# A change to a kernel

A Trainium2 kernel in raw Bass. Each change is traced through the code before it is run; then its result is given, and at the end why.

## The inputs

From the reference program:

~~~python
D_MODEL = 1024
BATCH = 1
SEQ = 512
DEPTH = 1
PLE_DIM = 256
SGU_WIDTH = D_MODEL
SGU_CHUNK = 128
SGU_GROUPS = 8
SGU_GROUP_WIDTH = SGU_WIDTH // SGU_GROUPS
V_DIM = 128
MLA_HEADS = D_MODEL // V_DIM
QK_NOPE = 128
QK_ROPE = 64
QK_DIM = QK_NOPE + QK_ROPE
Q_LORA = 384
KV_LORA = 256
ROPE_THETA = 10000.0
Q_BLOCK = 128
N_EXPERTS = 64
N_GROUPS = 8
EXPERTS_PER_GROUP = N_EXPERTS // N_GROUPS
TOPK_GROUPS = 4
TOP_K = 8
EXPERT_FF = 256
SHARED_FF = 256
ROUTED_SCALE = 2.5
NORM_EPS = 1e-6
LN_EPS = 1e-5
NEG_INF = -1e30
kernel_name = 'hybrid_sgu_mla_moe_block'
_drawn_inputs = setup_inputs
def setup_inputs(seed: int = 0) -> dict:
    key = jax.random.key(seed)
    ks = iter(jax.random.split(key, 48))
    f32 = jnp.float32
    L = DEPTH
    def nrm(shape, fan_in):
        return jax.random.normal(next(ks), shape, f32) * (fan_in ** -0.5)
    def gain(shape):
        return 1.0 + 0.05 * jax.random.normal(next(ks), shape, f32)
    def small(shape, s):
        return s * jax.random.normal(next(ks), shape, f32)
    in_width = sum(_in_sizes())
    x = jax.random.normal(next(ks), (BATCH, SEQ, D_MODEL), f32)
    p = jax.random.normal(next(ks), (L, BATCH, SEQ, PLE_DIM), f32)
    offsets = jax.random.randint(next(ks), (BATCH, 1), 0, 4096, dtype=jnp.int32)
    positions = offsets + jnp.arange(SEQ, dtype=jnp.int32)[None, :]
    return {
        'x': x,
        'p': p,
        'positions': positions,
        'g_mix': gain((L, D_MODEL)),
        'w_in': nrm((L, D_MODEL, in_width), D_MODEL),
        'sgu_ln_g': gain((L, SGU_WIDTH)),
        'sgu_ln_b': small((L, SGU_WIDTH), 0.02),
        'sgu_w': nrm((L, SGU_GROUPS, SGU_CHUNK, SGU_CHUNK), SGU_CHUNK),
        'sgu_b': small((L, SGU_GROUPS, SGU_CHUNK), 0.02),
        'mla_g_qa': gain((L, Q_LORA)),
        'mla_w_qb': nrm((L, Q_LORA, MLA_HEADS * QK_DIM), Q_LORA),
        'mla_g_kva': gain((L, KV_LORA)),
        'mla_w_kvb': nrm((L, KV_LORA, MLA_HEADS * (QK_NOPE + V_DIM)), KV_LORA),
        'qk_g_q_nope': gain((L, QK_NOPE)),
        'qk_g_k_nope': gain((L, QK_NOPE)),
        'qk_g_q_rope': gain((L, QK_ROPE)),
        'qk_g_k_rope': gain((L, QK_ROPE)),
        'w_o': nrm((L, D_MODEL, D_MODEL), D_MODEL),
        'g_ffn': gain((L, D_MODEL)),
        'w_router': nrm((L, D_MODEL, N_EXPERTS), D_MODEL),
        'b_router': small((L, N_EXPERTS), 0.01),
        'w_exp_gate': nrm((L, N_EXPERTS, D_MODEL, EXPERT_FF), D_MODEL),
        'w_exp_up': nrm((L, N_EXPERTS, D_MODEL, EXPERT_FF), D_MODEL),
        'w_exp_down': nrm((L, N_EXPERTS, EXPERT_FF, D_MODEL), EXPERT_FF),
        'w_sh_gate': nrm((L, D_MODEL, SHARED_FF), D_MODEL),
        'w_sh_up': nrm((L, D_MODEL, SHARED_FF), D_MODEL),
        'w_sh_down': nrm((L, SHARED_FF, D_MODEL), SHARED_FF),
        'g_ple_in': gain((L, D_MODEL)),
        'w_ple_gate': nrm((L, D_MODEL, D_MODEL), D_MODEL),
        'w_ple_proj': nrm((L, PLE_DIM, D_MODEL), PLE_DIM),
        'g_ple_out': gain((L, D_MODEL)),
    }
def setup_inputs(seed=0):
    import zlib
    import numpy as np
    out = dict(_drawn_inputs(seed))
    spreads = {}
    factors = {'qk_g_q_rope': 2.764, 'g_ple_in': 8.0, 'g_ple_out': 2.88}
    for name, (base, spread) in spreads.items():
        noise = np.random.default_rng([zlib.crc32(name.encode()), seed]).standard_normal(out[name].shape)
        drawn = base * np.exp(spread * noise) if base else spread * noise
        out[name] = jnp.asarray(drawn.astype(out[name].dtype))
    for name, factor in factors.items():
        out[name] = (out[name] * factor).astype(out[name].dtype)
    return out
~~~

## The kernel

This version passes the check below. Parts that the changes do not touch are left out, as marked.

~~~python
import concourse.bass as bass
from concourse import mybir
# ... lines 3 to 9 stand in the diff
    SEQ, D = a["x"].shape[1], a["x"].shape[2]
    NT, KD = SEQ // P, D // P
    PLE = a["p"].shape[3]
    G = a["sgu_w"].shape[1]
    QL, KVL = a["mla_w_qb"].shape[1], a["mla_w_kvb"].shape[1]
    NOPE, ROPE = a["qk_g_q_nope"].shape[1], a["qk_g_q_rope"].shape[1]
    H = a["mla_w_qb"].shape[2] // (NOPE + ROPE)
    QK, VD, HR = NOPE + ROPE, P, ROPE // 2
    E = a["w_router"].shape[2]
    FF = a["w_exp_gate"].shape[3]
    NG, TOPG, TOPK = 8, 4, 8
# ... lines 21 to 24 left out
    LAT = QL + KVL + ROPE
    KQ, KKV, KF = QL // P, KVL // P, FF // P
    OFF_U, OFF_V, OFF_LAT, OFF_GA, OFF_GB = 0, D, 2 * D, 2 * D + LAT, 3 * D + LAT
    NA = H * NT
# ... lines 29 to 35 stand in the diff
    y_dram = nc.dram_tensor("expert_rows", (SEQ * TOPK, D), F32, kind="Internal").ap()
    ctx = ExitStack()
# ... lines 38 to 43 stand in the diff
            return t[:, at:at + x * y].rearrange("p (x y) -> p x y", x=x)
        def v3(t, at, x, y, z):
# ... lines 46 to 60 stand in the diff
            base += n
            return base - n
        o_qT = take(H * SEQ)
# ... lines 64 to 78 stand in the diff
        wsp = v2(arena, o_qrT, G, P)
        wspT = v2(arena, o_qrT + G * P, G, P)
        latT = v2(arena, o_latT, KQ + KKV, SEQ)
        lat = v2(arena, o_qc, NT, LAT)
        qc = [v3(arena, o_qc + i * NT * 2 * QK, NT, 2, QK) for i in range(2)]
# ... lines 84 to 88 left out
        kpeT = arena[:, o_kpeT:o_kpeT + SEQ]
# ... lines 90 to 99 left out
        work = sb("work", 3328)
# ... lines 101 to 109 left out
        rt = [v3(work, 2 * D + i * 256, NT, 2, HR) for i in range(2)]
        qrot = v3(work, 0, NT, 2, ROPE)
        kprot = v3(work, 512, NT, 2, ROPE)
        ang = [v2(work, D + i * P, NT, HR) for i in range(6)]
        h3 = [work[:, i * D:(i + 1) * D] for i in range(2)]
# ... lines 115 to 121 stand in the diff
        rank = v2(rank_, 0, E, NT)
        wr = sb("wr", KD * E)
        brt = sb("brt", E)
        sm = sb("small", 208)
        smi = sb("smalli", 8, I32)
        NSMALL = 4
        gidx = [sb(f"gidx{i}", 1, U32) for i in range(4)]
        sidx = [sb(f"sidx{i}", 1, U32) for i in range(2)]
# ... lines 130 to 132 left out
        ROWS = [("positions", NT), ("g_mix", KD), ("g_ple_in", KD), ("sgu_b", G), ("mla_g_qa", KQ),
                ("mla_g_kva", KKV), ("qk_g_q_nope", 1), ("qk_g_k_nope", 1)]
        NROW = sum(n for _, n in ROWS)
        col = {}
        for name, n in ROWS:
            first = sum(len_ for _, len_ in ROWS[:len(col)])
            col[name] = sm[:, first:first + n]
        posf, gmix, gple, bsp = col["positions"], col["g_mix"], col["g_ple_in"], col["sgu_b"]
# ... lines 141 to 144 left out
        st = [sm[:, 44 + 4 * i:48 + 4 * i] for i in range(8)]
        ssl, msl = sm[:, 76:88], sm[:, 88:100]
# ... lines 147 to 157 left out
        rt_M = v2(work, D + 768, NT, E)
        rt_gt = work[:, 0:256].rearrange("p (t g h) -> p t g h", t=NT, g=NG)
        rt_eq = work[:, 256:512].rearrange("p (t g h) -> p t g h", t=NT, g=NG)
        g8 = v3(work, 512, NT, NG, 8)
        gs, gr, gm, t8 = (v2(work, 768 + 32 * i, NT, 8) for i in range(4))
# ... lines 163 to 169 stand in the diff
        ld_x = [sem(f"x_loaded{t}") for t in range(NT)]
        ld_small, ld_pos, ld_wsp, ld_ln = sem("small_loaded"), sem("pos_loaded"), sem("wsp_loaded"), sem("ln_loaded")
        ld_late = sem("late_loaded")
        win_ready = [sem(f"win_ready{i}") for i in range(2)]
        const_pool = sem("const_pool")
        dve_step, pool_step = sem("dve_step"), sem("pool_step")
        rms_sq, rms_ms, rms_rt, rms_x = sem("rms_sq"), sem("rms_ms"), sem("rms_rt"), sem("rms_x")
        tr_done, tr_free = sem("tr_done"), [sem(f"tr_free{i}") for i in range(2)]
# ... lines 178 to 187 stand in the diff
        o_ready, ya_add = sem("o_ready"), sem("ya_add")
        ple_ms, ple_rt, ple_n = sem("ple_ms"), sem("ple_rt"), sem("ple_n")
        h2_n, h2_st, pn_st = sem("h2_n"), sem("h2_stored"), sem("pn_stored")
        rt_logit, rt_score, m_ready = sem("rt_logit"), sem("rt_score"), sem("m_ready")
        rk_done, ks_done, rank_ready, R_ready, nb_ready = sem("rk_done"), sem("ks_done"), sem("rank_ready"), sem("R_ready"), sem("nb_ready")
        sh_gu, sh_silu, sh_a, sh_at, sh_aT, sh_dn, sh_y = (sem(f"sh_{n}") for n in ("gu", "silu", "a", "at", "aT", "dn", "y"))
        held = sem("held")
        xg_zero = sem("xg_zero")
        w_gu = [sem(f"w_gu{r}") for r in range(RING)]
        w_dn = [sem(f"w_dn{r}") for r in range(RING)]
        sel_ready, tab_done, tab_sum, idx_ready = sem("sel_ready"), sem("tab_done"), sem("tab_sum"), sem("idx_ready")
        gath = [sem(f"gathered{i}") for i in range(2)]
        scat = [sem(f"scattered{i}") for i in range(2)]
        xt_done, xta, xtb = sem("xt_done"), sem("xt_evac_a"), sem("xt_evac_b")
        gu_done, silu_done, a_ready, at_done, at_ready = sem("gu_done"), sem("silu_done"), sem("a_ready"), sem("at_done"), sem("at_ready")
        dn_done, yA, yB = sem("dn_done"), sem("y_evac_a"), sem("y_evac_b")
        yt_ld = [sem(f"yt_loaded{t}") for t in range(NT)]
        pn_ld, yt_add, yt_red = sem("pn_loaded"), sem("yt_add"), sem("yt_red")
        f_sq, f_ms, f_rt, f_h3 = sem("f_sq"), sem("f_ms"), sem("f_rt"), sem("f_h3")
        g_done, g_sig, g_x, out_st = sem("g_done"), sem("g_sig"), sem("g_x"), sem("out_stored")
        T_H, T_WSP, T_LAT, T_KPE, T_Q = 0, 2 * NT, 2 * NT + 2, 2 * NT + 2 + KQ + KKV, 2 * NT + 3 + KQ + KKV
        T_K = T_Q + 3 * (H // 2)
        T_M = T_K + H
        T_P = T_M + 2 * NT
        T_H2 = T_P + PLE // P
        T_MT = T_H2 + 2 * NT
        T_H3 = T_MT + 2
# ... lines 215 to 220 stand in the diff
            if w < W_Q:
                return 4 * (w + 1)
            if w < W_KV:
                return P_Q + 4 * (w - W_Q + 1)
# ... lines 225 to 227 left out
        def win_count(w):
            return 16 * (w // 2 + 1) + (16 if w % 2 and w >= W_SHGU else 0)
# ... lines 230 to 239 left out
        def _(sp):
            for t in range(NT):
                sp.dma_start(x[:, t, :], a["x"][0, t * P:(t + 1) * P, :]).then_inc(ld_x[t], 16)
            def free(w):
                if w < W_SHGU:
                    sp.wait_ge(pj_done, last_P(w))
                else:
                    sp.wait_ge(sh_gu if w == W_SHGU else sh_dn, NT)
            def chunk(w, dst, src):
                if w >= 2:
# ... lines 250 to 256 stand in the diff
                      w_in[:, off:off + n].rearrange("(k p) n -> p k n", p=P))
            for c in range(4):
                w = W_Q + c
                chunk(w, v2(win, win_at(w), KQ, 2 * QK),
# ... lines 261 to 287 left out
            for g, name in enumerate(("w_sh_gate", "w_sh_up")):
                at0 = win_at(W_SHGU) + g * KD * FF
                sp.dma_start(win[:, at0:at0 + KD * FF],
                             a[name][0].rearrange("(p k) f -> p (k f)", p=P)).then_inc(win_ready[1], 16)
# ... lines 292 to 327 left out
        def _(pool):
            steps = [0]
            def link(ins):
                steps[0] += 1
                ins.then_inc(pool_step, 1)
                pool.wait_ge(pool_step, steps[0])
# ... lines 334 to 338 left out
            for m in (ident, identb):
                pool.affine_select(out=m[:, :], in_=m[:, :], compare_op=ALU.not_equal, fill=1.0, base=0,
                                   pattern=[[-1, P]], channel_multiplier=1)
            pool.affine_select(out=negmask[:, :], in_=negmask[:, :], compare_op=ALU.is_ge, fill=-BIG, base=0,
                               pattern=[[-1, P]], channel_multiplier=1)
            pool.affine_select(out=tri[:, :], in_=tri[:, :], compare_op=ALU.is_ge, fill=0.0, base=-1,
                               pattern=[[1, P]], channel_multiplier=-1).then_inc(const_pool, 1)
# ... lines 346 to 350 left out
            pool.affine_select(out=wsp, in_=wsp, compare_op=ALU.is_ge, fill=0.0, base=0,
                               pattern=[[0, G], [-1, P]], channel_multiplier=1).then_inc(wsp_m, 1)
# ... lines 353 to 355 left out
            for tab, g in ((tabq, gqr), (tabk, gkr)):
                for i, (trig, half) in enumerate(((ang[4], 0), (ang[5], 1), (ang[4], 1), (ang[5], 0))):
                    gain = g[:, half * HR:(half + 1) * HR].unsqueeze(1).broadcast_to([P, NT, HR])
                    last = pool.tensor_tensor(tab[i], trig, gain, ALU.mult)
            link(last)
            pool.memset(addc[:, 0:1], 4096.0)
            pool.memset(addc[:, 1:2], float(4096 * TOPK))
            pool.iota(pcol, pattern=[[0, 1]], base=0, channel_multiplier=1,
# ... lines 364 to 370 stand in the diff
                    return z.unsqueeze(2).broadcast_to([P, NT, 2, HR]) if len(z.shape) == 3 else z
                t1, t2 = rt
                for d, s1, s2, i1, i2, op in ((dst1, src1, src2, 0, 1, ALU.subtract),
                                              (dst2, src2, src1, 2, 3, ALU.add)):
# ... lines 375 to 382 left out
            rotate(kr[:, :, 0:HR], kr[:, :, HR:ROPE], tabk,
                   kprot[:, :, :, 0:HR], kprot[:, :, :, HR:ROPE], True).then_inc(kp_rot, 1)
            pool.wait_ge(ld_ln, 32)
            for t in range(NT):
# ... lines 387 to 397 stand in the diff
                    pool.wait_ge(kp_rot, 1)
                else:
                    pool.wait_ge(tr_done, step_T(c - 1))
# ... lines 401 to 407 stand in the diff
                dst = ya[:, i, h * VD:(h + 1) * VD]
                pool.tensor_tensor(dst, dst, otmp[n % 2], ALU.add).then_inc(ya_add, 1)
            pool.wait_ge(pn_st, 16 * NT)
            pool.memset(ya_[:, 0:2 * D], 0.0).then_inc(xg_zero, 1)
# ... lines 412 to 414 left out
            pool.wait_ge(xg_zero, 1)
            last_token, last_row = pool.to_reg(SEQ - 1), pool.to_reg(SEQ * TOPK - 1)
            def gather(b, q, j):
                pool.wait_ge(idx_ready, at(b, q, 1, j + 1))
# ... lines 419 to 433 stand in the diff
                    scatter(b, q, j - 1)
                if q is not None or j + 3 < E:
                    gather(b, q, j + 3)
            with pool.Fori(0, n_pass) as b:
# ... lines 438 to 451 left out
        def _(act):
            def small(dst, src):
                act.dma_start(dst, src).then_inc(ld_small, 16)
            act.dma_start(pos_i, a["positions"][0].rearrange("(t p) -> t p", p=P)).then_inc(ld_pos, 16)
            first = NT
            for name, n in ROWS[1:]:
                src = a[name][0] if name == "sgu_b" else a[name][0].rearrange("(k p) -> k p", p=P)
                act.dma_start(rows[first:first + n, :], src).then_inc(ld_pos, 16)
                first += n
            act.dma_start(wsp, a["sgu_w"][0].rearrange("g i j -> i g j")).then_inc(ld_wsp, 16)
            small(gqr[:, :], bc(a["qk_g_q_rope"][0], ROPE))
            small(gkr[:, :], bc(a["qk_g_k_rope"][0], ROPE))
            small(brt[:, :], bc(a["b_router"][0], E))
# ... lines 465 to 512 stand in the diff
                if k < KQ + KKV:
                    gain = gqa[:, k:k + 1] if k < KQ else gkva[:, k - KQ:k - KQ + 1]
                    act.activation(latT[:, k, :], bank[4 + T % 2][:, :], ACT.Copy, scale=gain).then_inc(tr_free[T % 2], 1)
                else:
                    act.activation(kpeT, bank[4 + T % 2][:, :], ACT.Copy).then_inc(tr_free[T % 2], 1)
            for s in range(9):
                if s < 8:
                    for t in range(NT):
                        n = P_Q + 4 * s + t
                        act.wait_ge(pj_done, n + 1)
                        if t == 0:
                            if s >= 1:
                                act.wait_ge(qk_ms, s)
                            if s >= 2:
                                act.wait_ge(tr_done, step_T(s - 2))
                            if s == 0:
                                act.wait_ge(ln_v, NT)
                        b_ = bank[n % 4]
                        if s < 4:
                            src = b_[:, 0:2 * QK].rearrange("p (h d) -> p h d", h=2)
                            act.activation(qc[s % 2][:, t], src, ACT.Copy)
                            act.activation(sqc[:, t], src, ACT.Square).then_inc(pj_free[n % 4], 1)
                        else:
# ... lines 536 to 539 left out
                            act.activation(V[:, t, 2 * c:2 * c + 2, :], src[:, :, NOPE:], ACT.Copy).then_inc(pj_free[n % 4], 1)
                if 1 <= s <= 4:
                    c = s - 1
                    for h in range(2):
                        T = T_Q + 3 * c + h
                        act.wait_ge(tr_done, T + 1)
                        act.activation(qT[:, 2 * c + h, :], bank[4 + T % 2][:, :], ACT.Copy, scale=gqk).then_inc(tr_free[T % 2], 1)
# ... lines 547 to 550 left out
            for s in range(NA + 1):
                if s < NA:
# ... lines 553 to 557 left out
                    act.activation(probs[s % 2][:, 0:W], bank[s % 2][:, 0:W], ACT.Exp, bias=nm[:, s % 4:s % 4 + 1],
                                   accum_out=rs[:, s % 4:s % 4 + 1]).then_inc(exp_done, 1)
# ... lines 560 to 571 left out
            for k in range(PLE // P):
                T = T_P + k
# ... lines 574 to 580 left out
            for n in range(2 * NT):
# ... lines 582 to 585 left out
                b_ = bank[(P_PLE + n) % 4]
# ... lines 587 to 618 left out
            def step(b, q, j):
                free = q is None
# ... lines 621 to 652 left out
            def gate(t):
                for half in range(2):
# ... lines 655 to 657 left out
                    act.activation(gt[:, half * 512:(half + 1) * 512], bank[2 * (t % 2) + half][:, :],
                                   ACT.Sigmoid).then_inc(g_sig, 1)
            for t in range(NT):
                act.wait_ge(yt_red, t + 1)
                if t >= 2:
                    act.wait_ge(tr_done, T_H3 + 2 * (t - 1))
                act.activation(h3[t % 2], x[:, t, :], ACT.Square, accum_out=st[0][:, t:t + 1]).then_inc(f_sq, 1)
                act.wait_ge(f_ms, t + 1)
                act.activation(st[2][:, t:t + 1], st[1][:, t:t + 1], ACT.Sqrt).then_inc(f_rt, 1)
# ... lines 667 to 670 left out
        def _(dve):
            steps = [0]
            def link(ins):
                steps[0] += 1
                ins.then_inc(dve_step, 1)
                dve.wait_ge(dve_step, steps[0])
            def mean(dst, src, n, eps):
                return dve.tensor_scalar(dst, src, 1.0 / n, eps, ALU.mult, ALU.add)
            def rep(z, shape, axis):
                return z.unsqueeze(axis).broadcast_to(shape)
            def half_T(T):
                return bank[4 + T % 2][:, :].rearrange("p (k q) -> p k q", k=4)
            dve.wait_ge(const_pool, 2)
# ... lines 684 to 696 stand in the diff
                dve.wait_ge(rms_rt, t + 1)
                link(dve.reciprocal(st[3][:, t:t + 1], st[2][:, t:t + 1]))
# ... lines 699 to 704 stand in the diff
            C2 = float(np.round((TWO_PI - C1) * 2.0 ** 21) / 2.0 ** 21)
            C3 = float(np.float32(TWO_PI - C1 - C2))
            MAGIC, PI = 12582912.0, 3.1415925
            link(dve.tensor_tensor(ang[0], rep(posf, [P, NT, HR], 2), rep(invf, [P, NT, HR], 1), ALU.mult))
            for dst, shift in ((ang[1], 0.0), (ang[3], 0.25)):
                link(dve.tensor_scalar(ang[2], ang[0], 1.0 / TWO_PI, shift, ALU.mult, ALU.add))
                link(dve.tensor_scalar(ang[2], ang[2], MAGIC, MAGIC, ALU.add, ALU.subtract))
                link(dve.scalar_tensor_tensor(dst, ang[2], -C1, ang[0], ALU.mult, ALU.add))
                link(dve.scalar_tensor_tensor(dst, ang[2], -C2, dst, ALU.mult, ALU.add))
                link(dve.scalar_tensor_tensor(dst, ang[2], -C3, dst, ALU.mult, ALU.add))
                link(dve.tensor_scalar(dst, dst, shift * TWO_PI, PI, ALU.add, ALU.min))
# ... lines 716 to 721 stand in the diff
            dve.wait_ge(lat_rt, 1)
            link(dve.reciprocal(msl, ssl))
# ... lines 724 to 731 stand in the diff
                dve.tensor_scalar(st[3][:, t:t + 1], mv[:, t, 1:2], LN_EPS, None, ALU.add).then_inc(ln_ms, 1)
            dve.wait_ge(ln_rt, 1)
            link(dve.reciprocal(st[5], st[4]))
# ... lines 735 to 740 stand in the diff
                dst = ya[:, :, g * P:(g + 1) * P]
                dve.scalar_tensor_tensor(dst, bank[n % 4][:, :].rearrange("p (t c) -> p t c", t=NT),
                                         bsp[:, g:g + 1], dst, ALU.add, ALU.mult).then_inc(pj_free[n % 4], 1)
            for s in range(9):
                if s < 8:
                    dve.wait_ge(pj_free[3], (P_Q + 4 * s) // 4 + 1)
# ... lines 747 to 750 left out
                    if s < 4:
                        mean(msq[:, 8:16], ssq[:, 8:16], ROPE, EPS)
                    mean(msq[:, 0:8], ssq[:, 0:8], NOPE, EPS).then_inc(qk_ms, 1)
                if 1 <= s <= 4:
                    T = T_Q + 3 * (s - 1) + 2
# ... lines 756 to 763 stand in the diff
                        dve.tensor_copy(kT[:, 2 * (s - 5) + h, :], bank[4 + T % 2][:, :]).then_inc(tr_free[T % 2], 1)
                if s < 8:
                    dve.wait_ge(qk_rt, s + 1)
                    n = 16 if s < 4 else 8
# ... lines 768 to 771 left out
                    dve.tensor_tensor(z[:, :, 0:NOPE], z[:, :, 0:NOPE], rep(msq[:, 0:8], [P, 8, NOPE], 2),
                                      ALU.mult).then_inc(qk_n, 1)
            for s in range(NA + 2):
# ... lines 775 to 779 left out
                if s >= 2:
# ... lines 781 to 786 left out
                    dve.scalar_tensor_tensor(otmp[n % 2], bank[2 + n % 2][:, 0:VD], rinv[:, n % 4:n % 4 + 1],
                                             sigb[:, i, h * VD:(h + 1) * VD], ALU.mult, ALU.mult).then_inc(o_ready, 1)
            for T in range(T_M + 1, T_M + 2 * NT, 2):
                t = (T - T_M) // 2
                dve.wait_ge(tr_done, T + 1)
                dve.tensor_copy(hT[:, 4:8, t * P:(t + 1) * P], half_T(T)).then_inc(tr_free[1], 1)
            for c in range(2):
                for t in range(NT):
                    n = P_WO + 4 * c + t
                    dve.wait_ge(pj_done, n + 1)
                    dst = x[:, t, c * 512:(c + 1) * 512]
# ... lines 798 to 873 left out
            def hidden(j, w):
                dst = a_[j % 2].rearrange("q k p -> q p k")
# ... lines 876 to 880 left out
            def sh_out(m):
                dve.wait_ge(sh_dn, m + 1)
                for half in range(2):
                    dst = x[:, m, half * 512:(half + 1) * 512]
# ... lines 885 to 888 left out
            for i in range(2):
                T = T_MT + i
                dve.wait_ge(tr_done, T + 1)
                dve.tensor_copy(MT[:, i * 256:(i + 1) * 256], bank[4 + T % 2][0:E, 0:256]).then_inc(tr_free[T % 2], 1)
            sh_hidden(2)
            dve.wait_ge(rk_done, 1)
            Mv = rt_M.rearrange("p t e -> p e t")
            pr = bank[0][:, 0:NT * E].rearrange("p (t e) -> p e t", t=NT)
            link(dve.scalar_tensor_tensor(rank, pr, 1.0, Mv, ALU.add, ALU.mult))
# ... lines 898 to 904 stand in the diff
            sh_out(0)
            sh_hidden(3)
            dve.wait_ge(ks_done, 1)
# ... lines 908 to 913 left out
            n_pass = dve.value_load(nb_i, min_val=1, max_val=NPASS_MAX)
            def select(b, q, j):
                if q is not None or j >= 2:
                    dve.wait_ge(tab_done, at(b, q, 1, j - 1))
# ... lines 918 to 924 stand in the diff
                if not free or j + 3 < E:
                    select(b, q, j + 3)
                if not free or 0 <= j < E:
# ... lines 928 to 935 left out
                if not free or 1 <= j <= E:
# ... lines 937 to 941 left out
                    dve.tensor_copy(yo[n % 2][:, 512:1024], bank[7][:, :]).then_inc(yB, 1)
                if not free or j + 3 < E:
# ... lines 944 to 950 left out
                    dve.tensor_tensor(gidx[n % 4][:, :], slots[n % 4][:, 0:1], addc[:, 0:1], ALU.add).then_inc(idx_ready, 1)
# ... lines 952 to 961 left out
            def gated(t):
                for half in range(2):
                    dve.wait_ge(g_sig, 2 * t + half + 1)
                    sl = slice(half * 512, (half + 1) * 512)
# ... lines 966 to 968 left out
            for t in range(NT):
# ... lines 970 to 976 left out
                mean(st[1][:, t:t + 1], st[0][:, t:t + 1], D, EPS).then_inc(f_ms, 1)
                dve.wait_ge(f_rt, t + 1)
                link(dve.reciprocal(st[3][:, t:t + 1], st[2][:, t:t + 1]))
                dve.tensor_scalar(h3[t % 2], x[:, t, :], st[3][:, t:t + 1], None, ALU.mult).then_inc(f_h3, 1)
                for half in range(2):
                    T = T_H3 + 2 * t + half
                    dve.wait_ge(tr_done, T + 1)
                    dve.tensor_tensor(hT[:, 4 * half:4 * half + 4, t * P:(t + 1) * P], half_T(T),
                                      rep(gple[:, 4 * half:4 * half + 4], [P, 4, P], 2), ALU.mult).then_inc(tr_free[T % 2], 1)
# ... lines 986 to 989 left out
        def _(pe):
            def transposes(T, srcs, rows=P):
                if T >= 2:
                    pe.wait_ge(tr_free[T % 2], T // 2)
                for i, src in enumerate(srcs):
                    last = pe.transpose(bank[4 + T % 2][0:rows, i * P:(i + 1) * P], src, ident[:, :])
                last.then_inc(tr_done, 1)
            def project(n, pairs, width):
                if n >= 4:
                    pe.wait_ge(pj_free[n % 4], n // 4)
# ... lines 1000 to 1004 left out
            def tok(t):
                return slice(t * P, (t + 1) * P)
            pe.wait_ge(const_pool, 1)
            pe.wait_ge(rows_ready, 1)
            pe.transpose(bank[7][:, 0:NROW], rows[0:NROW, :], ident[0:NROW, 0:NROW]).then_inc(cols_done, 1)
            for t in range(NT):
# ... lines 1011 to 1036 stand in the diff
            pe.wait_ge(kp_rot, 1)
            transposes(T_KPE, [kprot[:, t].rearrange("p h d -> p (h d)") for t in range(NT)])
            pe.wait_ge(ln_v, NT)
            for i in range(2):
                pe.wait_ge(tr_free[i], T_LAT // 2)
            for g in range(G):
                n = P_SGU + g
                project(n, [(wspT[:, g, :], vbuf[:, :, g * P:(g + 1) * P])], 512).then_inc(pj_done, 1)
            for i in range(2):
                pe.wait_ge(tr_free[i], T_Q // 2)
            for s in range(9):
                if s < 8:
                    w = W_Q + s
                    pe.wait_ge(win_ready[w % 2], win_count(w))
                    nk, k0, width = (KQ, 0, 2 * QK) if s < 4 else (KKV, KQ, 512)
                    rhs = v2(win, win_at(w), nk, width)
                    for t in range(NT):
                        project(P_Q + 4 * s + t, [(latT[:, k0 + k, tok(t)], rhs[:, k, :]) for k in range(nk)],
                                width).then_inc(pj_done, 1)
# ... lines 1056 to 1065 left out
            for i in range(4):
                pe.wait_ge(pj_free[i], P_WO // 4)
            for i in range(2):
                pe.wait_ge(tr_free[i], T_M // 2)
            for s in range(NA + 2):
                if s < NA:
# ... lines 1072 to 1075 left out
                    b_ = bank[s % 2]
# ... lines 1077 to 1154 left out
            for m in range(NT + 2):
# ... lines 1156 to 1159 left out
                if m == 2:
                    pe.wait_ge(m_ready, 1)
                    pe.wait_ge(sh_aT, 1)
                    for i in range(2):
                        T = T_MT + i
# ... lines 1165 to 1200 left out
            def step(b, q, j):
                free = q is None
# ... lines 1203 to 1289 left out
~~~

## The check

Each version is built for the chip and then run in the instruction-level simulator with its race detector on. The run must end, and the outputs must be finite and agree with the reference within bounds. A version can fail by a data race, a semaphore race, a deadlock, NaN or inf, wrong values, a read of memory that it has not written, or a refusal by the build. The simulator fills memory that was never written with NaN and refuses most reads of bytes that still belong to an earlier tile.

## Change 1, to the kernel above

~~~diff
--- before.py
+++ after.py
@@ -3,7 +3,7 @@
 from contextlib import ExitStack
 import numpy as np
 def hybrid_block_kernel(nc, a, out):
-    F32, BF16 = mybir.dt.float32, mybir.dt.bfloat16
+    F32, F32R, BF16 = mybir.dt.float32, mybir.dt.float32r, mybir.dt.bfloat16
     I32, U32 = mybir.dt.int32, mybir.dt.uint32
     ALU, ACT, AX = mybir.AluOpType, mybir.ActivationFunctionType, mybir.AxisListType
     P = 128
@@ -29,7 +29,8 @@
     RING = 4
     WGU, WDN = KD * 2 * FF, KF * D
     WEXP = WGU + WDN
-    NPASS_MAX = SEQ // P
+    NS = 104
+    NPASS_MAX = -(-SEQ // NS)
     Q_LOOP = (E - 8) // RING
     h2_dram = nc.dram_tensor("h2_rows", (SEQ, D), F32, kind="Internal").ap()
     pn_dram = nc.dram_tensor("ple_rows", (SEQ, D), F32, kind="Internal").ap()
@@ -38,6 +39,11 @@
     with ctx:
         def sb(name, width, dt=F32):
             return ctx.enter_context(nc.sbuf_tensor(name, [P, width], dt))
+        def sb2(name, width):
+            with nc.sbuf_tensor(name + "_r", [P, width], F32R) as alias:
+                pass
+            t = sb(name, width)
+            return t, alias
         def sem(name):
             return ctx.enter_context(nc.semaphore(name))
         def v2(t, at, x, y):
@@ -46,15 +52,16 @@
             return t[:, at:at + x * y * z].rearrange("p (x y z) -> p x y z", x=x, y=y)
         xr_ = sb("resid", NT * D)
         x = v2(xr_, 0, NT, D)
-        hT_ = sb("hT", KD * SEQ)
+        hT_, hT_r_ = sb2("hT", KD * SEQ)
         hT = v2(hT_, 0, KD, SEQ)
         V = v3(hT_, 0, NT, H, VD)
-        win = sb("win", 2 * 4096)
+        hT_hi = v2(hT_r_, 0, KD, SEQ)
+        win, win_r = sb2("win", 2 * 4096)
         ya_ = sb("ya", NT * D)
         ya = v2(ya_, 0, NT, D)
         xg = [ya_[:, i * D:(i + 1) * D] for i in range(2)]
         yo = [ya_[:, (2 + i) * D:(3 + i) * D] for i in range(2)]
-        arena = sb("arena", RING * WEXP)
+        arena, arena_r = sb2("arena", RING * WEXP)
         base = 0
         def take(n):
             nonlocal base
@@ -64,15 +71,18 @@
         o_kT = take(H * SEQ)
         o_sigb = take(NT * D)
         o_qrT = take(H // 2 * SEQ)
-        o_latT = take((KQ + KKV) * SEQ)
         o_qc = take(2 * NT * 2 * QK)
         o_sq = take(NT * 2 * QK)
         o_spare = take(512)
+        o_tab = take(2 * 4 * NT * HR)
         o_kpeT = take(SEQ)
-        o_tab = take(2 * 4 * NT * HR)
+        o_latT = take((KQ + KKV) * SEQ)
         assert base <= RING * WEXP
         qT, kT = v2(arena, o_qT, H, SEQ), v2(arena, o_kT, H, SEQ)
-        vbuf, siga = v2(arena, o_qT, NT, D), v2(arena, o_kT, NT, D)
+        vbuf = v2(arena, o_qT, NT, D)
+        whi, whi_r = v2(arena, o_kT, KD, 512), v2(arena_r, o_kT, KD, 512)
+        hT_lo = v2(arena_r, o_kpeT, KD, SEQ)
+        assert o_kpeT + KD * SEQ <= RING * WEXP
         sigb = v2(arena, o_sigb, NT, D)
         hst = [arena[:, o_sigb + i * D:o_sigb + (i + 1) * D] for i in range(4)]
         qrT = v2(arena, o_qrT, H // 2, SEQ)
@@ -115,7 +125,7 @@
         gt = work[:, 2 * D:3 * D]
         ident, tri, ones = sb("ident", P), sb("tri", P), sb("ones", P)
         identb, negmask = sb("identb", P, BF16), sb("negmask", P, BF16)
-        iota = sb("iota", SEQ)
+        iota = sb("iota", (NPASS_MAX - 1) * NS + P)
         R = sb("R", E * NT * 9, BF16)
         Rv = R[:, :].rearrange("p (e t c) -> p e t c", e=E, t=NT)
         rank_ = sb("rank", E * NT)
@@ -163,7 +173,7 @@
         rden = work[:, 896:896 + NT]
         low = v2(work, 900, 8, 8)
         MT = work[0:E, 0:SEQ]
-        cmp_ = work[:, 964:968]
+        cmp_ = work[:, 964:964 + NPASS_MAX]
         addt = sm[:, 176:180]
         pcol = sm[:, 192:193]
         bank = [ctx.enter_context(nc.psum_tensor(f"bank{i}", [P, 512], F32)) for i in range(8)]
@@ -178,10 +188,11 @@
         pj_done, pj_free = sem("pj_done"), [sem(f"pj_free{i}") for i in range(4)]
         lat_sq, lat_ms, lat_rt, lat_n = sem("lat_sq"), sem("lat_ms"), sem("lat_rt"), sem("lat_n")
         ang_r, sincos, tables, kp_rot = sem("ang_r"), sem("sincos"), sem("tables"), sem("kp_rot")
-        rows_ready, cols_done = sem("rows_ready"), sem("cols_done")
+        rows_ready, cols_done, cols_ready = sem("rows_ready"), sem("cols_done"), sem("cols_ready")
+        hi_ready, lo_ready, whi_used, hT_hi_ready = sem("hi_ready"), sem("lo_ready"), sem("whi_used"), sem("hT_hi_ready")
+        ga_sig = sem("gate_a_sigmoid")
         wsp_m = sem("wsp_masked")
         ln_ms, ln_rt, ln_x, ln_v = sem("ln_ms"), sem("ln_rt"), sem("ln_x"), sem("ln_v")
-        ya_g = sem("ya_gated")
         qk_ms, qk_rt, qk_n, q_rot = sem("qk_ms"), sem("qk_rt"), sem("qk_n"), sem("q_rot")
         s_done, nm_ready, exp_done = sem("s_done"), sem("nm_ready"), sem("exp_done")
         pt_done, pt_ready, pv_done = sem("pt_done"), sem("pt_ready"), sem("pv_done")
@@ -215,6 +226,8 @@
         assert T_H3 % 2 == 0 and T_H2 % 2 == 0
         P_SGU, P_Q, P_KV, P_WO, P_PLE = 40, 48, 64, 80, 88
         W_Q, W_KV, W_WO, W_PROJ, W_SHGU, W_SHDN, W_GATE = 10, 14, 18, 20, 21, 22, 23
+        def chunk_width(w):
+            return (QL, KVL + ROPE)[w] if w < 2 else 512
         def win_at(w):
             return (w % 2) * 4096
         def last_P(w):
@@ -250,7 +263,7 @@
                     free(w - 2)
                 sp.dma_start(dst, src).then_inc(win_ready[w % 2], 16)
             cols = [(OFF_LAT, QL), (OFF_LAT + QL, KVL + ROPE)]
-            for off in (OFF_U, OFF_V, OFF_GA, OFF_GB):
+            for off in (OFF_V, OFF_U, OFF_GA, OFF_GB):
                 cols += [(off, 512), (off + 512, 512)]
             for w, (off, n) in enumerate(cols):
                 chunk(w, v2(win, win_at(w), KD, n),
@@ -364,7 +377,7 @@
                       allow_small_or_imprecise_dtypes=True)
             pool.iota(addt, pattern=[[P, NT]], base=-4096, channel_multiplier=0,
                       allow_small_or_imprecise_dtypes=True)
-            pool.iota(iota[:, :], pattern=[[1, SEQ]], base=0, channel_multiplier=0,
+            pool.iota(iota[:, :], pattern=[[1, (NPASS_MAX - 1) * NS + P]], base=0, channel_multiplier=0,
                       allow_small_or_imprecise_dtypes=True).then_inc(const_pool, 1)
             def rotate(src1, src2, tab, dst1, dst2, dup):
                 def full(z):
@@ -387,11 +400,6 @@
                 pool.wait_ge(ln_x, t + 1)
                 link(pool.tensor_tensor(vbuf[:, t, :], vbuf[:, t, :], lng, ALU.mult))
                 pool.tensor_tensor(vbuf[:, t, :], vbuf[:, t, :], lnb, ALU.add).then_inc(ln_v, 1)
-            pool.wait_ge(pj_free[NT - 1], 8)
-            for g in range(G):
-                pool.wait_ge(pj_free[g % 4], 10 + g // 4 + 1)
-                sl = slice(g * P, (g + 1) * P)
-                pool.tensor_tensor(ya[:, :, sl], ya[:, :, sl], siga[:, :, sl], ALU.mult).then_inc(ya_g, 1)
             for c in range(4):
                 pool.wait_ge(qk_n, c + 1)
                 if c == 0:
@@ -401,7 +409,8 @@
                 z = qc[c % 2]
                 rotate(z[:, :, :, NOPE:NOPE + HR], z[:, :, :, NOPE + HR:QK], tabq,
                        qrot[:, :, :, 0:HR], qrot[:, :, :, HR:ROPE], False).then_inc(q_rot, 1)
-            pool.wait_ge(ya_g, G)
+            for i in range(4):
+                pool.wait_ge(pj_free[i], P_Q // 4)
             for n in range(NA):
                 h, i = divmod(n, NT)
                 pool.wait_ge(o_ready, n + 1)
@@ -419,15 +428,15 @@
                 if q is not None or j >= 2:
                     pool.wait_ge(xt_done, at(b, q, 1, j - 1))
                 pool.sem_inc(held, 1)
-                pool.indirect_dma_start(xg[j % 2], None, h2_dram,
-                                        bass.IndirectOffsetOnAxis(gidx[j % 4][:, 0:1], 0),
+                pool.indirect_dma_start(xg[j % 2][0:NS], None, h2_dram,
+                                        bass.IndirectOffsetOnAxis(gidx[j % 4][0:NS, 0:1], 0),
                                         bounds_check=last_token, oob_is_err=False).then_inc(gath[j % 2], 16)
             def scatter(b, q, j):
                 pool.wait_ge(yA, at(b, q, 1, j + 1))
                 pool.wait_ge(yB, at(b, q, 1, j + 1))
                 pool.sem_inc(held, 1)
-                pool.indirect_dma_start(y_dram, bass.IndirectOffsetOnAxis(sidx[j % 2][:, 0:1], 0),
-                                        yo[j % 2], None,
+                pool.indirect_dma_start(y_dram, bass.IndirectOffsetOnAxis(sidx[j % 2][0:NS, 0:1], 0),
+                                        yo[j % 2][0:NS], None,
                                         bounds_check=last_row, oob_is_err=False).then_inc(scat[j % 2], 16)
             def step(b, q, j):
                 if q is not None or 1 <= j <= E:
@@ -465,48 +474,73 @@
             small(wr[:, :], a["w_router"][0].rearrange("(p k) e -> p (k e)", p=P))
             act.dma_start(lng, bc(a["sgu_ln_g"][0], D)).then_inc(ld_ln, 16)
             act.dma_start(lnb, bc(a["sgu_ln_b"][0], D)).then_inc(ld_ln, 16)
+            def hT_evac(t):
+                for T in (T_H + 2 * t, T_H + 2 * t + 1):
+                    act.wait_ge(tr_done, T + 1)
+                    act.activation(hT_hi[:, 4 * (T % 2):4 * (T % 2) + 4, t * P:(t + 1) * P],
+                                   bank[4 + T % 2][:, :].rearrange("p (k q) -> p k q", k=4), ACT.Copy).then_inc(hT_hi_ready, 1)
+            def split(w):
+                n = chunk_width(w)
+                act.wait_ge(win_ready[w % 2], win_count(w))
+                for k in range(KD):
+                    if w >= 1:
+                        act.wait_ge(whi_used, KD * (w - 1) + k + 1)
+                    act.activation(whi_r[:, k, 0:n], v2(win, win_at(w), KD, n)[:, k, :], ACT.Copy,
+                                   scale=gmix[:, k:k + 1]).then_inc(hi_ready, 1)
             for t in range(NT):
                 act.wait_ge(ld_x[t], 16)
                 act.activation(hst[t], x[:, t, :], ACT.Square, accum_out=st[0][:, t:t + 1]).then_inc(rms_sq, 1)
                 act.wait_ge(rms_ms, t + 1)
                 act.activation(st[2][:, t:t + 1], st[1][:, t:t + 1], ACT.Sqrt).then_inc(rms_rt, 1)
+                if t >= 1:
+                    hT_evac(t - 1)
+            act.wait_ge(cols_ready, 1)
+            split(0)
+            hT_evac(NT - 1)
             act.wait_ge(ang_r, 2)
             act.activation(ang[5], ang[1], ACT.Sin).then_inc(sincos, 1)
             act.activation(ang[4], ang[3], ACT.Sin).then_inc(sincos, 1)
+            def evac(w, t):
+                act.wait_ge(pj_done, 4 * w + t + 1)
+                b_ = bank[t]
+                half = slice((w % 2) * 512, (w % 2 + 1) * 512)
+                if w == 0:
+                    act.activation(lat[:, t, 0:QL], b_[:, 0:QL], ACT.Copy)
+                    act.activation(trash(t * QL, QL), b_[:, 0:QL], ACT.Square,
+                                   accum_out=ssl[:, t:t + 1]).then_inc(pj_free[t], 1)
+                elif w == 1:
+                    act.activation(lat[:, t, QL:LAT], b_[:, 0:KVL + ROPE], ACT.Copy)
+                    act.activation(trash(NT * QL + t * KVL, KVL), b_[:, 0:KVL], ACT.Square,
+                                   accum_out=ssl[:, NT + t:NT + t + 1])
+                    act.activation(trash(NT * (QL + KVL) + t * ROPE, ROPE), b_[:, KVL:KVL + ROPE], ACT.Square,
+                                   accum_out=ssl[:, 2 * NT + t:2 * NT + t + 1]).then_inc(pj_free[t], 1)
+                elif w < 4:
+                    act.activation(vbuf[:, t, half], b_[:, :], ACT.Gelu_apprx_tanh).then_inc(pj_free[t], 1)
+                elif w < 6:
+                    act.activation(ya[:, t, half], b_[:, :], ACT.Gelu_apprx_tanh).then_inc(pj_free[t], 1)
+                elif w < 8:
+                    act.activation(b_[:, :], b_[:, :], ACT.Sigmoid).then_inc(ga_sig, 1)
+                else:
+                    act.activation(sigb[:, t, half], b_[:, :], ACT.Sigmoid).then_inc(pj_free[t], 1)
+            def trash(first, n):
+                return arena[:, o_sigb + first:o_sigb + first + n]
+            act.wait_ge(tr_done, T_WSP)
+            for w in range(W_Q):
+                for t in range(NT):
+                    if t == NT - 1 and w + 1 < W_Q:
+                        split(w + 1)
+                    evac(w, t)
+                    if w == 2 and t == 1:
+                        act.wait_ge(lat_ms, 3)
+                        act.activation(ssl, msl, ACT.Sqrt).then_inc(lat_rt, 1)
+                    if w == 4 and t == 2:
+                        act.wait_ge(ln_ms, NT)
+                        act.activation(st[4], st[3], ACT.Sqrt).then_inc(ln_rt, 1)
             for i in range(2):
                 T = T_WSP + i
                 act.wait_ge(tr_done, T + 1)
                 act.activation(wspT[:, 4 * i:4 * i + 4, :], bank[4 + T % 2][:, :].rearrange("p (g i) -> p g i", g=4),
                                ACT.Copy).then_inc(tr_free[T % 2], 1)
-            for t in range(NT):
-                act.wait_ge(pj_done, t + 1)
-                act.activation(lat[:, t, 0:QL], bank[t][:, 0:QL], ACT.Copy)
-                act.activation(arena[:, o_latT + t * QL:o_latT + (t + 1) * QL], bank[t][:, 0:QL], ACT.Square,
-                               accum_out=ssl[:, t:t + 1]).then_inc(pj_free[t], 1)
-            for t in range(NT):
-                act.wait_ge(pj_done, NT + t + 1)
-                act.activation(lat[:, t, QL:LAT], bank[t][:, 0:KVL + ROPE], ACT.Copy)
-                act.activation(arena[:, o_latT + 4 * QL + t * KVL:o_latT + 4 * QL + (t + 1) * KVL], bank[t][:, 0:KVL], ACT.Square, accum_out=ssl[:, NT + t:NT + t + 1])
-                act.activation(kpeT[:, t * ROPE:(t + 1) * ROPE], bank[t][:, KVL:KVL + ROPE], ACT.Square,
-                               accum_out=ssl[:, 2 * NT + t:2 * NT + t + 1]).then_inc(pj_free[t], 1)
-            act.wait_ge(lat_ms, 3)
-            act.activation(ssl, msl, ACT.Sqrt).then_inc(lat_rt, 1)
-            for w in range(2, 6):
-                for t in range(NT):
-                    act.wait_ge(pj_done, 4 * w + t + 1)
-                    c = w % 2
-                    dst = (ya if w < 4 else vbuf)[:, t, c * 512:(c + 1) * 512]
-                    act.activation(dst, bank[t][:, :], ACT.Gelu_apprx_tanh).then_inc(pj_free[t], 1)
-            act.wait_ge(ln_ms, NT)
-            act.activation(st[4], st[3], ACT.Sqrt).then_inc(ln_rt, 1)
-            for w in range(6, 10):
-                for t in range(NT):
-                    act.wait_ge(pj_done, 4 * w + t + 1)
-                    if w == 8 and t == 0:
-                        act.wait_ge(tr_done, T_WSP)
-                    c = w % 2
-                    dst = (siga if w < 8 else sigb)[:, t, c * 512:(c + 1) * 512]
-                    act.activation(dst, bank[t][:, :], ACT.Sigmoid).then_inc(pj_free[t], 1)
             for k in range(KQ + KKV + 1):
                 T = T_LAT + k
                 act.wait_ge(tr_done, T + 1)
@@ -684,13 +718,20 @@
             dve.wait_ge(ld_pos, 16 * len(ROWS))
             dve.tensor_copy(rows[0:NT, :], pos_i).then_inc(rows_ready, 1)
             dve.wait_ge(cols_done, 1)
-            link(dve.tensor_copy(sm[:, 0:NROW], bank[7][:, 0:NROW]))
+            dve.tensor_copy(sm[:, 0:NROW], bank[7][:, 0:NROW]).then_inc(cols_ready, 1)
+            dve.wait_ge(cols_ready, 1)
             def h_evac(t):
                 for half in range(2):
                     T = T_H + 2 * t + half
-                    dve.wait_ge(tr_done, T + 1)
-                    dve.tensor_tensor(hT[:, 4 * half:4 * half + 4, t * P:(t + 1) * P], half_T(T),
-                                      rep(gmix[:, 4 * half:4 * half + 4], [P, 4, P], 2), ALU.mult).then_inc(tr_free[T % 2], 1)
+                    dve.wait_ge(hT_hi_ready, T + 1)
+                    ks, q = slice(4 * half, 4 * half + 4), slice(t * P, (t + 1) * P)
+                    dve.tensor_tensor(hT_lo[:, ks, q], half_T(T), hT[:, ks, q], ALU.subtract).then_inc(tr_free[T % 2], 1)
+            def split(w):
+                n = chunk_width(w)
+                for k in range(KD):
+                    dve.wait_ge(hi_ready, KD * w + k + 1)
+                    dve.scalar_tensor_tensor(v2(win_r, win_at(w), KD, n)[:, k, :], v2(win, win_at(w), KD, n)[:, k, :],
+                                             gmix[:, k:k + 1], whi[:, k, 0:n], ALU.mult, ALU.subtract).then_inc(lo_ready, 1)
             for t in range(NT):
                 dve.wait_ge(rms_sq, t + 1)
                 mean(st[1][:, t:t + 1], st[0][:, t:t + 1], D, EPS).then_inc(rms_ms, 1)
@@ -699,6 +740,7 @@
                 dve.tensor_scalar(hst[t], x[:, t, :], st[3][:, t:t + 1], None, ALU.mult).then_inc(rms_x, 1)
                 if t >= 1:
                     h_evac(t - 1)
+            split(0)
             h_evac(NT - 1)
             TWO_PI = 2 * np.pi
             C1 = 6.28125
@@ -716,6 +758,8 @@
                 dve.tensor_scalar(dst, dst, -PI, None, ALU.max).then_inc(ang_r, 1)
             link(dve.tensor_tensor(gqk, gqn, gkn, ALU.mult))
             link(dve.tensor_scalar(gqk, gqk, SCALE, None, ALU.mult))
+            split(1)
+            split(2)
             dve.wait_ge(pj_free[NT - 1], 2)
             for i, n in enumerate((QL, KVL, ROPE)):
                 mean(msl[:, i * NT:(i + 1) * NT], ssl[:, i * NT:(i + 1) * NT], n, EPS).then_inc(lat_ms, 1)
@@ -724,8 +768,10 @@
             for i, (o, n) in enumerate(((0, QL), (QL, KVL), (QL + KVL, ROPE))):
                 dst = lat[:, :, o:o + n]
                 dve.tensor_tensor(dst, dst, rep(msl[:, i * NT:(i + 1) * NT], [P, NT, n], 2), ALU.mult).then_inc(lat_n, 1)
-            for t in range(NT):
-                dve.wait_ge(pj_free[t], 6)
+            split(3)
+            split(4)
+            for t in range(NT):
+                dve.wait_ge(pj_free[t], 4)
                 dve.bn_stats(bst[t % 2][:, 0:6], vbuf[:, t, 0:512])
                 link(dve.bn_stats(bst[t % 2][:, 6:12], vbuf[:, t, 512:1024]))
                 link(dve.bn_aggr(mv[:, t, :], bst[t % 2]))
@@ -735,6 +781,16 @@
             for t in range(NT):
                 dve.tensor_scalar(vbuf[:, t, :], vbuf[:, t, :], mv[:, t, 0:1], st[5][:, t:t + 1],
                                   ALU.subtract, ALU.mult).then_inc(ln_x, 1)
+            split(5)
+            split(6)
+            for w in (6, 7):
+                for t in range(NT):
+                    if t == NT - 1:
+                        split(w + 1)
+                    dve.wait_ge(ga_sig, 4 * (w - 6) + t + 1)
+                    dst = ya[:, t, (w % 2) * 512:(w % 2 + 1) * 512]
+                    dve.tensor_tensor(dst, dst, bank[t][:, :], ALU.mult).then_inc(pj_free[t], 1)
+            split(9)
             for g in range(G):
                 n = P_SGU + g
                 dve.wait_ge(pj_done, n + 1)
@@ -756,8 +812,6 @@
                     dve.wait_ge(tr_done, T + 1)
                     dve.tensor_copy(qrT[:, s - 1, :], bank[4 + T % 2][:, :]).then_inc(tr_free[T % 2], 1)
                 elif s >= 5:
-                    if s == 5:
-                        dve.wait_ge(ya_g, G)
                     for h in range(2):
                         T = T_K + 2 * (s - 5) + h
                         dve.wait_ge(tr_done, T + 1)
@@ -898,7 +952,7 @@
             dve.tensor_scalar(rank_[:, :], rank_[:, :], -1.0, None, ALU.add).then_inc(rank_ready, 1)
             link(dve.tensor_reduce(cmp_[:, 0:1], bank[0][:, NT * E:NT * E + E], AX.X, ALU.max))
             for i in range(1, NPASS_MAX):
-                last = dve.tensor_scalar(cmp_[:, i:i + 1], cmp_[:, 0:1], float(P * i), None, ALU.is_gt)
+                last = dve.tensor_scalar(cmp_[:, i:i + 1], cmp_[:, 0:1], float(NS * i), None, ALU.is_gt)
             link(last)
             link(dve.tensor_reduce(cmp_[:, 0:1], cmp_[:, 1:NPASS_MAX], AX.X, ALU.add))
             dve.tensor_scalar(nb_i, cmp_[0:1, 0:1], 1.0, None, ALU.add).then_inc(nb_ready, 1)
@@ -918,7 +972,7 @@
                 e = j if q is None else q * RING + j
                 r_ = rank[:, e, :] if q is None else rank[:, bass.ds(e, 1), :].rearrange("p o t -> p (o t)")
                 dve.tensor_tensor(S_[j % 2], rep(r_, [P, NT, P], 2),
-                                  iota[:, bass.ds(b * P, P)].unsqueeze(1).broadcast_to([P, NT, P]),
+                                  iota[:, bass.ds(b * NS, P)].unsqueeze(1).broadcast_to([P, NT, P]),
                                   ALU.is_equal).then_inc(sel_ready, 1)
             def step(b, q, j):
                 free = q is None
@@ -1011,26 +1065,34 @@
                 pe.wait_ge(rms_x, t + 1)
                 for half in range(2):
                     transposes(T_H + 2 * t + half, blocks(hst[t], half))
+            def z_chunk(slot, width, free, before):
+                lo = v2(win_r, win_at(slot), KD, width)
+                for t in range(NT):
+                    if free is None:
+                        for i in range(2):
+                            pe.wait_ge(tr_free[i], t + 1)
+                    else:
+                        pe.wait_ge(pj_free[t], free)
+                    for k in range(KD):
+                        if t == 0:
+                            pe.wait_ge(lo_ready, before + k + 1)
+                        x_hi, x_lo = hT_hi[:, k, tok(t)], hT_lo[:, k, tok(t)]
+                        w_hi, w_lo = whi_r[:, k, 0:width], lo[:, k, :]
+                        b_ = bank[t][:, 0:width]
+                        pe.matmul(b_, x_hi, w_hi, start=(k == 0), stop=False)
+                        last = pe.matmul(b_, x_lo, w_hi, start=False, stop=False)
+                        if t == NT - 1:
+                            last.then_inc(whi_used, 1)
+                        last = pe.matmul(b_, x_hi, w_lo, start=False, stop=(k == KD - 1))
+                    last.then_inc(pj_done, 1)
+            z_chunk(0, QL, None, 0)
+            z_chunk(1, KVL + ROPE, 1, KD)
+            with pe.Fori(1, W_Q // 2) as i:
+                for slot in range(2):
+                    z_chunk(slot, 512, i * 2 + slot, i * (2 * KD) + slot * KD)
             pe.wait_ge(wsp_m, 1)
             for i in range(2):
                 transposes(T_WSP + i, [wsp[:, g, :] for g in range(4 * i, 4 * i + 4)])
-            for i in range(2):
-                pe.wait_ge(tr_free[i], NT)
-            def z_chunk(slot, width, free, ready):
-                pe.wait_ge(win_ready[slot], ready)
-                rhs = v2(win, win_at(slot), KD, width)
-                for t in range(NT):
-                    if free is not None:
-                        pe.wait_ge(pj_free[t], free)
-                    for k in range(KD):
-                        last = pe.matmul(bank[t][:, 0:width], hT[:, k, tok(t)], rhs[:, k, :],
-                                         start=(k == 0), stop=(k == KD - 1))
-                    last.then_inc(pj_done, 1)
-            z_chunk(0, QL, None, 16)
-            z_chunk(1, KVL + ROPE, 1, 16)
-            with pe.Fori(1, W_Q // 2) as i:
-                for slot in range(2):
-                    z_chunk(slot, 512, i * 2 + slot, i * 16 + 16)
             pe.wait_ge(lat_n, 3)
             for k in range(KQ + KKV):
                 transposes(T_LAT + k, [lat[:, t, k * P:(k + 1) * P] for t in range(NT)])
~~~

### Trace

1. The diff, hunk by hunk.
   - F32R is added. `NS = 104`, and `NPASS_MAX` = ceil(512/104) = 5.
   - `sb2` gives a second F32R handle over `hT`, `win` and `arena`.
   - Arena order changes. `whi` lies at `o_kT` and `hT_lo` at `o_kpeT`; `siga` goes.
   - `iota` widens to 544 and `cmp_` to 5.
   - New semaphores are `cols_ready`, `hi_ready`, `lo_ready`, `whi_used`, `hT_hi_ready` and `ga_sig`; `ya_g` goes.
   - V is projected before U.
   - Pool loses the gate multiply, and gather and scatter take 104 rows.
   - Act gains `hT_evac`, `split` and `evac`, with scratch `trash` in `o_sigb`.
   - DVE gains `split`, the low part of hT and the gate multiply.
   - PE's `z_chunk` runs three matmuls per k, and the wsp transposes move after it.

2. Aliases and space. `sb2` opens and closes the F32R tensor, then allocates one of the same size, so both names get the same address and no peak remains. Readers match writers by name: `hT_hi` and `whi_r` are written by Act, `hT_lo` and `win_r` by DVE, all before PE reads them. Growth is 32 fp32 in `iota`, or 128 bytes per partition; the full total has left-out terms.

3. Arena sums: qT 4096, kT 4096, sigb 4096, qrT 2048, qc 3072, sq 1536, spare 512, tab 1024 put `o_kpeT` at 20480. Adding 8*512 = 4096 gives 24576, and RING*WEXP = 4*(4096+2048) = 24576. The assert holds exactly. `hT_lo` covers kpeT and latT, not tab. `whi` is 4096, exactly kT. `trash` ends at 4*(384+256+64) = 2816, inside sigb.

4. hT halves. Act waits `tr_done` T+1, writes `hT_hi`, and increments `hT_hi_ready`. DVE waits T+1, subtracts from the same bank, and increments `tr_free[T % 2]`. Does PE overwrite bank 4 or 5 while Act still reads? `tr_free` comes after DVE, which came after Act, so the chain covers both. Transposes 6 and 7 need `tr_free` 3, supplied by `h_evac(2)` inside the loop, before `split(0)`.

5. Start-up order. Act: `hT_evac(2)`, `cols_ready`, `split(0)`, `hT_evac(3)`. DVE: `h_evac(2)`, `split(0)`, `h_evac(3)`. DVE set `cols_ready` earlier, and `split(0)` has no `whi_used` wait. PE chunk 0 at t waits both `tr_free` ≥ t+1; t=3 needs 4, which follows `split(0)`. No cycle here.

6. whi reuse. For w=1, k=0, Act waits `whi_used` 1, from the second matmul at t=3, k=0 of chunk 0, the last reader of that slice. DVE's read precedes `lo_ready`, which PE awaited at t=0. For w=9, k=7 the wait is 72 = 9 chunks times 8. The third matmul reads only `w_lo`, kept until `pj_done` frees the window.

7. Does `split(w+1)` before `evac(w, 3)` deadlock? Chunk w at t=3 needs `pj_free[3]` ≥ w, from the preceding evacuation of chunk w-1.
   - Chunk 1: Act evacuates t=0..2 and enters `split(2)`; PE t=3 needs `pj_free[3]` ≥ 1, given by `evac(0,3)`. DVE's `split(2)` follows hi 17..24.
   - At w=2, t=1 Act waits `lat_ms` 3; DVE has finished `split(2)` and needs `pj_free[3]` ≥ 2, already given.
   - At w=4, t=2 Act waits `ln_ms` 4; DVE has done `split(4)` and needs `pj_free[t]` ≥ 4, from `evac(3,t)`.
   - Then DVE waits `ln_rt`, runs `split(5)` and `split(6)`, matching Act.

   The order is consistent.

8. Gate chunks. At w=6 Act applies Sigmoid in place in bank t, fp32, legal in PSUM. DVE waits `ga_sig` 1, 2, 3 and frees banks 0..2. At t=3 both engines reach chunk 7's split, which needs PE chunk 6 t=3, needing `pj_free[3]` ≥ 6 from `evac(5,3)`. Then `ga_sig` 4 lets DVE free bank 3 to 7. At w=7 the split of chunk 8 needs chunk 7 t=3 with `pj_free[3]` ≥ 7, present. Chunk 9's split needs `pj_free[3]` ≥ 8, from DVE at w=7. Each `pj_free` ends at 10, which SGU expects from 40//4.

9. Fori counts. `i * (2 * KD) + slot * KD` gives 16 for w=2 and 72 for w=9, equal to 8w. `i * 2 + slot` is w. Both agree with the producers.

10. ya after the removed Pool block. DVE's SGU instruction reads products from every t. The Trainium skill's VectorE page warns that DRAIN does not secure a same-engine read-after-write, so a semaphore path is needed. PE chunk 8 waited `pj_free[t]` ≥ 8 for all four t before SGU produced `pj_done`, and DVE waits on that. Pool's add now waits all `pj_free` ≥ 12, ten chunks plus two SGU groups: ordered.

11. Is kT overwritten too early without the `ya_g` wait? DVE writes kT after T_K transposes, issued by PE after every chunk. latT and kpeT are written after T_LAT transposes, also after the last read of `hT_lo`. `trash` waits `tr_done` 8, so hst has been consumed.

12. The wsp move. T=8 and 9 need `tr_free` 4, present. Act evacuates them after its chunk loop, which depends on no wsp transpose. T=10 then needs 5. PE waits `tr_free` T_LAT//2 = 5 before SGU, which closes wspT.

13. Arithmetic. gmix moves from hT to the weights: hi is rounded w*g, lo the remainder. Hi*hi, lo*hi and hi*lo are kept; the dropped lo*lo term is second order. `start` is only on k=0's first matmul, so accumulation follows the skill's PSUM flag rule.

14. Passes of 104. At b=4 iota covers 416..543, inside 544. Thresholds 104, 208, 312 and 416 give up to 5 passes, covering 512 ranks. Slots 104..127 are computed but not gathered or scattered, so the next pass owns them once. Rows 104..127 of `xg` stay zero from Pool's memset. `cmp_` reaches 968. Completion still adds 16.

15. Forecast: no fault follows from the printed lines. The riskiest new access is Act's overwrite of `whi_r` while PE and DVE work through the same slice, closed by `act.wait_ge(whi_used, KD * (w - 1) + k + 1)`. Residual doubt lies in unprinted placements and the alias handles.

Verdict before the run: it passes the check (chance of passing: 82 in 100).

### Result

The version read memory that it had not written, or went out of bounds.

~~~text
RuntimeError: Attempt to read data for sbuf tensor hT (id: 8) accessed memory that's potentially conflicting with
  - hT_r (line 43, 
~~~

## Trying a fix

The message names a read through `hT` (id 8) of bytes held by `hT_r`, whose line 43 is the alias allocation in `sb2`; the text is cut after it. Act's `hT_evac` writes `hT_hi`, a view of `hT_r_`. After `hT_hi_ready`, DVE's new `h_evac` reads the same bytes as `hT[:, ks, q]`, a view of `hT_`. The wait orders the two, but the simulator's ownership goes by handle, so equal addresses do not help. Step 2's claim that readers match writers holds for PE only. Here the repair is to read through the handle that wrote, as PE does; writing through `hT` as plain F32 would lose the F32R output. DVE's `split` repeats the slip: Act writes `whi_r`, DVE reads `whi`. The `win` reads follow DMA writes through `win` and are sound.

~~~diff
--- before.py
+++ after.py
@@ -81,5 +81,5 @@
         qT, kT = v2(arena, o_qT, H, SEQ), v2(arena, o_kT, H, SEQ)
         vbuf = v2(arena, o_qT, NT, D)
-        whi, whi_r = v2(arena, o_kT, KD, 512), v2(arena_r, o_kT, KD, 512)
+        whi_r = v2(arena_r, o_kT, KD, 512)
         hT_lo = v2(arena_r, o_kpeT, KD, SEQ)
         assert o_kpeT + KD * SEQ <= RING * WEXP
@@ -726,5 +726,5 @@
                     dve.wait_ge(hT_hi_ready, T + 1)
                     ks, q = slice(4 * half, 4 * half + 4), slice(t * P, (t + 1) * P)
-                    dve.tensor_tensor(hT_lo[:, ks, q], half_T(T), hT[:, ks, q], ALU.subtract).then_inc(tr_free[T % 2], 1)
+                    dve.tensor_tensor(hT_lo[:, ks, q], half_T(T), hT_hi[:, ks, q], ALU.subtract).then_inc(tr_free[T % 2], 1)
             def split(w):
                 n = chunk_width(w)
@@ -732,5 +732,5 @@
                     dve.wait_ge(hi_ready, KD * w + k + 1)
                     dve.scalar_tensor_tensor(v2(win_r, win_at(w), KD, n)[:, k, :], v2(win, win_at(w), KD, n)[:, k, :],
-                                             gmix[:, k:k + 1], whi[:, k, 0:n], ALU.mult, ALU.subtract).then_inc(lo_ready, 1)
+                                             gmix[:, k:k + 1], whi_r[:, k, 0:n], ALU.mult, ALU.subtract).then_inc(lo_ready, 1)
             for t in range(NT):
                 dve.wait_ge(rms_sq, t + 1)
~~~

Both DVE subtractions now read the high parts through the handles that Act wrote, as PE already does. Addresses, waits, counts and space are unchanged. Later users of `hT`, `arena` and `win` write through the plain handles before they read. The new risk is that DVE takes an F32R input beside an F32 one, which the build might refuse; a second fault beyond this early stop, in the gate chunks or the 104-row passes, is also possible. Passing is still the likelier outcome. Chance of passing: 77 in 100.

The patched version passed the check.

The run confirms that DVE may read through `hT_hi` and `whi_r` in this check, F32R beside F32; the patched version was not run on a chip. The patch only quiets the check: addresses, waits and order are as before, and nothing is given up. The `whi_r` hunk was not run alone, so its need is unproven. That later users of `hT`, `arena` and `win` write first rests partly on left-out lines.

## Why change 1 failed

The deciding rule comes from the check's text and its message: most reads of bytes that still belong to another tensor are refused, and equal addresses do not make two tensor names one. Before the change `hT`, `win` and `arena` each had a single handle, so a reader could not pick the wrong one.

Only the checker objects: DVE waits `hT_hi_ready`, incremented by Act's write, so in the code's own order a chip would read the same finished bytes.

The trace in hindsight. Step 2 went wrong: it said "Readers match writers by name" and named only PE as reader of `hT_hi` and `whi_r`. Step 4 then followed the DVE subtraction for order and bank reuse without asking under which name it reads. The printed `hT_hi = v2(hT_r_, 0, KD, SEQ)` beside `hT = v2(hT_, 0, KD, SEQ)`, with the check's refusal of bytes belonging to another tile, shows the fault before a run. Step 15's "no fault follows from the printed lines" is false for the same reason; its doubt about "the alias handles" was well placed.

In step 14, that slots 104 to 127 are "computed but not gathered or scattered" and that rows 104 to 127 of `xg` stay zero is supported by the printed `[0:NS]` slices and the memset of `ya_[:, 0:2 * D]`. The waits that step 10 names do stand in the code.

To carry over. When a change gives one stretch of SBUF two tensor handles, list for each written range the handle of the write and of every later read on every engine, since this checker refuses most reads through the other handle even where semaphores order them.
